# Hybrid layer: gated convolution, four-head matrix memory, gated mixing, feed-forward

A Trainium2 kernel in raw Bass, and a series of changes to it. Each change is traced through the code, then its result is given.

SP streams weight chunks into `wraw`; act copies each into a four-slot ring `whi`, DVE forms the remainder `wlo`, and PE multiplies the high and low parts into two PSUM slots that act and DVE drain. A first loop computes the gated linear unit, a loop over four heads computes scores, state updates and outputs with the four `side` banks as scratch, and later loops do gating, mixing and the feed-forward part. Pool loads per-head rows and states and stores the new states by DMA. Counting semaphores order everything: `hi_done` and `lo_done` for splits, `chunk_done` and `ready` for PE results, `drained` for freed slots, and separate counts for the `side` banks and the DMAs.

## The inputs

The reference program's inputs, by name, type and shape:

~~~text
x_prompt: float32 [1, 512, 1024]
x_sample: float32 [8, 4, 1024]
state_conv: float32 [1, 8, 30, 1024]
state_C: float32 [1, 8, 4, 512, 256]
state_n: float32 [1, 8, 4, 256]
state_m: float32 [1, 8, 4]
g_pre_mix: float32 [1, 1024]
w_in: float32 [1, 1024, 10248]
b_in: float32 [1, 10248]
w_dw: float32 [1, 31, 1024]
b_dw: float32 [1, 1024]
g_cln: float32 [1, 1024]
b_cln: float32 [1, 1024]
w_conv_out: float32 [1, 1024, 1024]
g_mh: float32 [1, 2048]
w_m_out: float32 [1, 2048, 1024]
w_o: float32 [1, 1024, 1024]
g_post_mix: float32 [1, 1024]
g_pre_ff: float32 [1, 1024]
w_ff1: float32 [1, 1024, 4096]
b_ff1: float32 [1, 4096]
w_ff2: float32 [1, 4096, 1024]
b_ff2: float32 [1, 1024]
g_post_ff: float32 [1, 1024]
~~~

## The kernel

This version passes the check below. Parts that the changes do not touch are left out, as marked.

~~~python
import concourse.bass as bass
from concourse import mybir
from contextlib import ExitStack
P = 128
D_MODEL = 1024
KT = D_MODEL // P
SEQ = 512
DEC_B, DEC_T = 8, 4
NS = DEC_B * DEC_T
TT = SEQ + NS
HALF = TT // 2
WIDTH = 31
HIST = WIDTH - 1
SROW = HIST + DEC_T
UCOLS = HIST + SEQ + DEC_B * SROW
HEADS = 4
DV, DK = 512, 256
VT, QT = DV // P, DK // P
ST = SEQ // P
EPS = 1e-6
CHUNK = KT * P
RING = 4
HID = 16
PERHEAD = 2 * QT + 2 * VT
C_GLU = 0
C_HEAD = C_GLU + 2 * KT
C_GATE = C_HEAD + HEADS * PERHEAD
C_CONV = C_GATE + 2 * KT
C_MEM = C_CONV + KT
C_OUT = C_MEM + 2 * KT
C_FF = C_OUT + KT
PERHALF = HID + 2 * KT
N_CHUNKS = C_FF + 2 * PERHALF
USES = ["q0", "q1", "k0", "k1", "v0", "v1", "v2", "v3", "v4", "kts", "kt01", "kt23",
        "o0", "cu0", "cu1", "o1", "cu2", "cu3", "o2", "cu4", "cu5", "o3", "cu6", "cu7",
        "pv0", "pv1", "pv2", "pv3", "cc01", "cc23"]
USES_HEAD = len(USES) // 2
BY_CHUNK = {"q0": 0, "q1": 1, "k0": 2, "k1": 3, "v4": 7, "o0": 8, "o1": 9, "o2": 10, "o3": 11}
BY_SLOT = [[n for n in USES[s::2] if n not in BY_CHUNK] for s in range(2)]
S_HEAD = KT
S_GATE = S_HEAD + HEADS * USES_HEAD
S_CONV = S_GATE + KT
S_MEM = S_CONV + KT // 2
S_OUT = S_MEM + KT // 2
S_FF = S_OUT + KT // 2
S_HALF = HID // 2 + KT // 2
COLS = {}
# ... lines 48 to 53 left out
N_COLS = _at
R_NEGM, R_M, R_WINTER, R_WK, R_DEC = 0, TT, 2 * TT, 2 * TT + NS, 2 * TT + 2 * NS
N_ROW = R_DEC + DEC_B
PT_AT = [0, 512, 896, 1152, 1280]
N_PT = 1280 + NS
ST_AT = [(0, 0), (1, 0), (2, 0), (1, 384), (2, 256)]
DVE_PER_HEAD = 148
class Steps:
    def __init__(self):
        self.n, self.off = 0, 0
    def loop(self, i, per):
        self.start, self.per, self.off = self.n, per, i * per
    def leave(self, turns):
        assert self.n - self.start == self.per, (self.n - self.start, self.per)
        self.n, self.off = self.start + self.per * turns, 0
    def add(self):
        self.n += 1
        return self.off + self.n
def hybrid_layer(nc, xT, wstream, w_gates, cols, b_gates, b_v, w_dw, hist, c_in, n_in, m_in,
                 yT, conv_p, conv_s, c_p, n_p, m_p, c_s, n_s, m_s):
    f32, f32r = mybir.dt.float32, mybir.dt.float32r
    ALU = mybir.AluOpType
    ACT = mybir.ActivationFunctionType
    X = mybir.AxisListType.X
    rows_dram = nc.dram_tensor("head_rows", (HEADS, N_ROW), f32, kind="Internal").ap()
    ctx = ExitStack()
    with ctx:
        cursor = [4224]
        def at(name, shape, dt, where=None):
            size = 4
            for n in shape[1:]:
                size *= n
            size = (size + 31) // 32 * 32
            where_ = cursor[0] if where is None else where
            t = nc.alloc_sbuf_tensor_at(name, shape, dt, offset=where_)
            if where is None:
                cursor[0] += size
            assert max(cursor[0], where_ + size) <= 229344, (name, cursor[0])
            return t
# ... lines 93 to 179 left out
        psum = [ctx.enter_context(nc.psum_tensor(f"product{s}", [P, 2, 512], f32)) for s in range(2)]
        side = ctx.enter_context(nc.psum_tensor("side", [P, 4, 512], f32))
        def tok(ap):
            return ap.rearrange("p (a n) -> p a n", a=2)
        def sem(name):
            return ctx.enter_context(nc.semaphore(name))
# ... lines 186 to 218 left out
        def c(name, j):
            return col[:, bass.ds(COLS[name] + j, 1)]
        def tile(buf, j, lo=0, n=TT):
            return buf[:, bass.ds(j, 1), lo:lo + n]
        def wait_filled(eng, h, name):
            s = USES.index(name) % 2
            if name in BY_CHUNK:
                eng.wait_ge(chunk_done, PERHEAD * h + (C_HEAD + BY_CHUNK[name] + 1))
            else:
                eng.wait_ge(ready[s], len(BY_SLOT[s]) * h + (BY_SLOT[s].index(name) + 1))
            return s
        def wait_drained(eng, h, name):
            n = USES.index(name)
            eng.wait_ge(drained[n % 2], USES_HEAD * h + (S_HEAD + n // 2 + 1))
        def apart(eng):
            eng.nop(nofuse=True)
        def halves(ap):
            return ap.rearrange("p a (s n) -> p (a s) n", s=2)
        def slot(s):
            return psum[s][:, :, 0:HALF]
        @block.sync
        def _(sp):
            stream = wstream.rearrange("(n s) p k m -> n s p k m", s=2)
            sp.dma_start(x0[:, :, :], xT).then_inc(x_in, 16)
            sp.dma_start(col[:, :], cols).then_inc(const_in, 16)
            sp.dma_start(wg[:, :, :], w_gates).then_inc(gate_in, 16)
            sp.dma_start(bg[:, :], b_gates).then_inc(gate_in, 16)
            sp.dma_start(m0[:, :], m_in).then_inc(gate_in, 16)
            for s in range(2):
                sp.dma_start(wraw[:, s, :, :], wstream[s, :, :, :]).then_inc(raw_in[s], 16)
            sp.dma_start(wdw[:, :, :], w_dw).then_inc(const_in, 16)
            sp.dma_start(nold[:, :, :, :], n_in).then_inc(const_in, 16)
            def load(first, last):
                with sp.Fori(first, last) as i:
                    for s in range(2):
                        sp.wait_ge(lo_done, 2 * i + (s - 1))
                        sp.dma_start(wraw[:, s, :, :],
                                     stream[bass.ds(i, 1), s, :, :, :].rearrange("a p k m -> p (a k) m")).then_inc(raw_in[s], 16)
            load(1, (C_OUT + 4) // 2)
            sp.wait_ge(mixed, KT)
            sp.dma_start(sgm[:, :, :], xT).then_inc(x2_in, 16)
            load((C_OUT + 4) // 2, N_CHUNKS // 2)
            for j in range(KT):
                sp.wait_ge(out_ready, j + 1)
                sp.dma_start(yT[:, j, :], y[:, j, :]).then_inc(out_saved, 16)
            sp.wait_ge(out_saved, 16 * KT)
            sp.wait_ge(conv_saved, 16 * 2 * KT)
            sp.wait_ge(small_saved, 16 * 3)
            sp.wait_ge(cst_saved, 16 * 2 * HEADS)
            for s in range(2):
                sp.wait_ge(c_saved[s], 16 * 4 * HEADS)
        @block.gpsimd
        def _(pool):
# ... lines 272 to 293 left out
                               pattern=[[DEC_T, DEC_B]], channel_multiplier=-1).then_inc(pool_step, 1)
            for ct in range(KT):
                dst = u[:, ct, HIST + SEQ:].rearrange("p (b r) -> p b r", r=SROW)[:, :, 0:HIST]
                pool.dma_start(dst, hist[:, ct, :, :]).then_inc(hist_in, 16)
            pool.wait_ge(rows_ready, 1)
            pool.dma_start(rows_dram, rout[:, :]).then_inc(rows_out, 16)
            pool.dma_start(m_p, rout[:, R_M + SEQ - 1:R_M + SEQ]).then_inc(small_saved, 16)
            pool.dma_start(m_s, rout[:, R_M + SEQ:R_M + TT]).then_inc(small_saved, 16)
            pool.wait_ge(rows_out, 16)
            pool.wait_ge(u_done, 2 * KT)
            pool.wait_ge(drained[1], KT)
            pool.wait_ge(hist_in, 16 * KT)
            for ct in range(KT):
                pool.dma_start(conv_p[:, ct, :], u[:, ct, SEQ:SEQ + HIST]).then_inc(conv_saved, 16)
                src = u[:, ct, HIST + SEQ:].rearrange("p (b r) -> p b r", r=SROW)[:, :, DEC_T:SROW]
                pool.dma_start(conv_s[:, ct, :, :], src).then_inc(conv_saved, 16)
            c_in5 = c_in.rearrange("(h b) p k v -> h b p k v", h=HEADS)
            c_s5 = c_s.rearrange("(h b) p k v -> h b p k v", h=HEADS)
            with pool.Fori(0, HEADS) as h:
                pool.wait_ge(head_done, h)
                pool.dma_start(hb[:, :], rows_dram[bass.ds(h, 1), :].broadcast_to([P, N_ROW])).then_inc(hb_in, 16)
                pool.dma_start(bv[:, :], b_v[bass.ds(h, 1), :].broadcast_to([P, DV])).then_inc(bv_in, 16)
                for b in range(2):
                    pool.wait_ge(c_saved[b], 64 * h)
                    pool.dma_start(crg[:, b, :, :], c_in5[bass.ds(h, 1), b, :, :, :].rearrange("a p k v -> p (a k) v")).then_inc(c_loaded[b], 16)
                for b in range(DEC_B):
                    n = USES.index(f"cu{b}")
                    pool.wait_ge(drained[n % 2], USES_HEAD * h + (S_HEAD + n // 2 + 1))
                    apart(pool)
                    pool.dma_start(c_s5[bass.ds(h, 1), b, :, :, :].rearrange("a p k v -> p (a k) v"), crg[:, b % 2, :, :]).then_inc(c_saved[b % 2], 16)
                    if b + 2 < DEC_B:
                        pool.wait_ge(c_saved[b % 2], 64 * h + 16 * (b // 2 + 1))
                        pool.dma_start(crg[:, b % 2, :, :], c_in5[bass.ds(h, 1), b + 2, :, :, :].rearrange("a p k v -> p (a k) v")).then_inc(c_loaded[b % 2], 16)
                for s in range(2):
                    pool.wait_ge(drained[s], USES_HEAD * h + (S_HEAD + USES_HEAD))
                pool.wait_ge(np_used, h + 1)
                pool.dma_start(c_p[bass.ds(h, 1), :, :, :].rearrange("a v p k -> p (a v) k"), cst[:, 0:VT, :]).then_inc(cst_saved, 16)
                pool.dma_start(n_p[bass.ds(h, 1), :], cst[0:1, VT, :]).then_inc(cst_saved, 16)
            pool.wait_ge(nn_ready, 2 * HEADS)
            pool.dma_start(n_s, nnew[:, :, :, :]).then_inc(small_saved, 16)
        @block.scalar
        def _(act):
            def hi(i, per, k):
                act.wait_ge(raw_in[k % 2], 8 * per * i + 16 * (k // 2 + 1))
                if k >= RING - 1:
                    act.wait_ge(chunk_done, per * i + (k - RING + 1))
                act.activation(whi[:, k % RING, :, :], wraw[:, k % 2, :, :], ACT.Copy).then_inc(hi_done, 1)
            def squares(n, j, src, k):
                if not isinstance(n, int) or n >= 2:
                    act.wait_ge(sq_added, n - 1)
                if not isinstance(n, int):
                    apart(act)
                act.activation(fr[:, k:k + 1, :], src, ACT.Square).then_inc(sq_ready, 1)
            def root(n):
                act.wait_ge(ms_ready, n)
                act.activation(rst[:, :], rst[:, :], ACT.Sqrt).then_inc(root_ready, 1)
# ... lines 350 to 352 left out
            act.wait_ge(gate_in, 48)
            act.activation(wghi[:, :, :], wg[:, :, :], ACT.Copy).then_inc(gw_hi, 1)
            root(1)
            for j in range(KT):
                act.wait_ge(tile_ready, j + 1)
                act.activation(tile(ahi, j), fr[:, 2 + j % 2:3 + j % 2, :], ACT.Copy).then_inc(opnd_hi, 1)
            for k in range(RING - 1):
                hi(0, 4, k)
            act.wait_ge(fx_ready, 1)
            act.activation(row["ex"][:, :], row["fg"][:, :], ACT.Abs).then_inc(act_step, 1)
            act.wait_ge(act_step, 1)
            act.activation(row["ex"][:, :], row["ex"][:, :], ACT.Exp, scale=-1.0).then_inc(act_step, 1)
            act.wait_ge(act_step, 2)
            act.activation(row["ex"][:, :], row["ex"][:, :], ACT.Ln, bias=1.0).then_inc(ln_ready, 1)
            act.wait_ge(rex_ready, 3)
            act.activation(rout[:, R_WINTER:N_ROW], rout[:, R_WINTER:N_ROW], ACT.Exp).then_inc(rex_done, 1)
            with act.Fori(0, KT // 2) as i:
                for k in range(4):
                    hi(i, 4, k + 3)
                    if k % 2 == 0:
                        j = 2 * i + k // 2
                        act.wait_ge(chunk_done, 4 * i + k + 1)
                        act.wait_ge(drained[1], j)
                        act.activation(halves(sg[:, :].rearrange("p (a t) -> p a t", a=1)), slot(0), ACT.Sigmoid,
                                       bias=c("b_ug", j)).then_inc(drained[0], 1)
            act.wait_ge(rowT_ready, 1)
            for s in range(ST + 1):
                n = P if s < ST else NS
                act.activation(acol[0:n, s, :], side[0:n, 3, 4 * s:4 * s + 4], ACT.Copy).then_inc(rowT_used, 1)
            act.activation(wkcol[:, :], side[0:NS, 3, 20:24], ACT.Copy).then_inc(rowT_used, 1)
            act.activation(mcol[:, :], side[0:NS, 3, 24:28], ACT.Exp, scale=-1.0).then_inc(rowT_used, 1)
            act.wait_ge(const_in, 48)
            with act.Fori(0, HEADS) as h:
                def use(name):
                    return wait_filled(act, h, name)
                def was_drained(name):
                    wait_drained(act, h, name)
                def split(k):
                    hi(h, PERHEAD, C_HEAD + k)
                split(3)
                split(4)
                act.wait_ge(hb_in, 16 * h + 16)
                act.activation(hb[:, R_M:R_M + SEQ], hb[:, R_M:R_M + SEQ], ACT.Exp, scale=-1.0).then_inc(expm_ready, 1)
                act.wait_ge(ready[1], len(BY_SLOT[1]) * h)
                act.wait_ge(rowT_used, ST + 3)
                act.wait_ge(ready[0], len(BY_SLOT[0]) * h)
                act.wait_ge(np_ready, h)
                act.activation(wkp[:, :], acol[:, 0:ST, bass.ds(h, 1)].rearrange("p s a -> p (s a)"), ACT.Exp,
                               bias=hb[:, R_NEGM + SEQ - 1:R_NEGM + SEQ]).then_inc(wkp_ready, 1)
                for s in range(ST - 1):
                    act.activation(pt[:, PT_AT[s] + P:PT_AT[s] + SEQ - P * s], hb[:, R_NEGM + P * (s + 1):R_NEGM + SEQ],
                                   ACT.Exp, bias=acol[:, s, bass.ds(h, 1)]).then_inc(w_ready, 1)
                split(5)
                s = use("k0")
                act.activation(halves(kT[:, 0:1, :]), slot(s), ACT.Identity, bias=c("b_k", 2 * h)).then_inc(drained[s], 1)
                split(6)
# ... lines 409 to 413 left out
                for s in range(ST):
                    d = pt[:, PT_AT[s]:PT_AT[s] + P]
                    act.activation(d, d, ACT.Exp, bias=acol[:, s, bass.ds(h, 1)]).then_inc(w_ready, 1)
                d = pt[0:NS, PT_AT[ST]:N_PT]
                act.activation(d, d, ACT.Exp, bias=acol[0:NS, ST, bass.ds(h, 1)]).then_inc(w_ready, 1)
                was_drained("v4")
                act.activation(vst[0:NS, :], vtok[0:NS, ST, :], ACT.Copy).then_inc(vs_hi, 1)
                act.activation(vst[64:96, :], vtok[0:NS, ST, :], ACT.Copy).then_inc(vs_all, 1)
                split(8)
                was_drained("kts")
                act.activation(kwh[:, :], kws[:, :], ACT.Copy).then_inc(kh_ready, 1)
                act.wait_ge(wkp_ready, h + 1)
                for half in range(2):
                    s = use(("kt01", "kt23")[half])
                    act.activation(kw[:, 2 * half, :], psum[s][:, 0, 0:DK], ACT.Copy,
                                   scale=wkp[:, 2 * half:2 * half + 1]).then_inc(act_step, 1)
                    act.activation(kw[:, 2 * half + 1, :], psum[s][:, 0, DK:2 * DK], ACT.Copy,
                                   scale=wkp[:, 2 * half + 1:2 * half + 2]).then_inc(drained[s], 1)
                split(9)
                split(10)
                for k in range(VT):
# ... lines 435 to 437 left out
                    if k == 0:
                        act.wait_ge(den_ready, h + 1)
                        act.activation(rden[:, :], side[:, 0, :], ACT.Abs).then_inc(den_abs, 1)
                        act.wait_ge(sden_ready, h + 1)
                        act.activation(sst[:, 0:1], side[0:NS, 2, 0:1], ACT.Abs).then_inc(sden_abs, 1)
                act.wait_ge(hs_ready, h + 1)
                act.activation(hsq[:, :], hs[:, :], ACT.Square, accum_out=sst[:, 2:3]).then_inc(hs_sq, 1)
                for k in range(VT):
                    was_drained(f"pv{k}")
                    if k == 3:
                        act.wait_ge(hsum_ready, 3 * h + 1)
                    dst = sqacc[:, :] if k == 0 else sqh[:, k % 2, :]
                    act.activation(dst, hr[:, k % 2, :], ACT.Square).then_inc(hsq_ready, 1)
                act.wait_ge(cst_saved, 32 * h)
                for half in range(2):
                    s = use(("cc01", "cc23")[half])
                    act.activation(cst[:, 2 * half:2 * half + 2, :].rearrange("p a k -> p (a k)"), psum[s][:, 0, :],
                                   ACT.Copy).then_inc(drained[s], 1)
                act.wait_ge(np_ready, h + 1)
                act.activation(cst[0:1, VT, :], side[0:1, 2, P:P + DK], ACT.Copy).then_inc(np_used, 1)
                act.wait_ge(hs_var, h + 1)
                act.activation(sst[:, 3:4], sst[:, 3:4], ACT.Sqrt).then_inc(hs_std, 1)
                act.wait_ge(var_ready, h + 1)
                act.activation(sqacc[:, :], sqacc[:, :], ACT.Sqrt).then_inc(std_ready, 1)
            act.wait_ge(head_done, HEADS)
            act.wait_ge(cst_saved, 32 * HEADS)
            for s in range(2):
                act.wait_ge(c_saved[s], 64 * HEADS)
            with act.Fori(0, KT // 4) as i:
                for k in range(4):
                    hi(i, 4, C_GATE + k + 3)
                    j = 4 * i + k
                    act.wait_ge(chunk_done, 4 * i + (C_GATE + k + 1))
                    act.activation(halves(tile(sgm, j)), slot(k % 2), ACT.Sigmoid, bias=c("b_gm", j)).then_inc(drained[k % 2], 1)
                    act.wait_ge(xc_ready, j + 1)
                    squares(j + KT, j, tile(u, j), k % 2)
            root(2)
            with act.Fori(0, KT // 4) as i:
                for k in range(4):
                    hi(i, 4, C_GATE + KT + k + 3)
                    j = 4 * i + k
                    act.wait_ge(chunk_done, 4 * i + (C_GATE + KT + k + 1))
                    act.activation(halves(tile(yc, j)), slot(k % 2), ACT.Sigmoid, bias=c("b_gc", j)).then_inc(drained[k % 2], 1)
                    act.wait_ge(cn_ready, j + 1)
# ... lines 482 to 484 left out
                    apart(act)
                    act.activation(tile(bhi, j), tile(u, j), ACT.Copy).then_inc(opnd_hi, 1)
            with act.Fori(0, KT // 4) as i:
                for k in range(4):
                    hi(i, 4, C_CONV + k + 3)
                    if k == 0:
                        act.wait_ge(chunk_done, C_CONV)
                        apart(act)
                    for q in range(2):
                        act.activation(tile(mhi, 8 * i + 2 * k + q), tile(hm, 8 * i + 2 * k + q), ACT.Copy).then_inc(mem_hi, 1)
            with act.Fori(0, KT // 2) as i:
                for k in range(4):
                    hi(i, 4, C_MEM + k + 3)
                    if k % 2 == 1:
                        j = 2 * i + k // 2
                        act.wait_ge(mixed, j + 1)
                        apart(act)
                        act.activation(tile(bhi, j), tile(yc, j), ACT.Copy).then_inc(opnd_hi, 1)
            with act.Fori(0, KT // 4) as i:
                for k in range(4):
                    hi(i, 4, C_OUT + k + 3)
                    j = 4 * i + k
                    act.wait_ge(chunk_done, 4 * i + (C_OUT + k + 1))
                    act.activation(halves(tile(y, j)), slot(k % 2), ACT.Copy).then_inc(drained[k % 2], 1)
                    act.wait_ge(drained[k % 2], 2 * i + (S_OUT + k // 2 + 1))
# ... lines 510 to 529 left out
                def down(i, ks):
                    for k in range(4):
                        if k in ks:
                            hi(i, 4, cf + HID + k + 3)
                        if k % 2 == 1:
                            j = 2 * i + k // 2
                            if f == 0:
                                act.wait_ge(chunk_done, 4 * i + (cf + HID + k + 1))
                                act.activation(halves(tile(sgm, j)), slot(k // 2), ACT.Identity, bias=c("b_ff2", j)).then_inc(drained[k // 2], 1)
                            else:
                                act.wait_ge(drained[k // 2], i + (sf + HID // 2 + 1))
                                squares(4 * KT + j, j, tile(y, j), k // 2)
# ... lines 542 to 548 left out
        def _(dve):
            V = nc.vector
            st = Steps()
            def mark(ins):
                ins.then_inc(dve_step, 1)
                return st.add()
            def lo(i, per, k):
                dve.wait_ge(hi_done, per * i + (k + 1))
                V.tensor_tensor(wlo[:, k % RING, :, :], wraw[:, k % 2, :, :], whi[:, k % RING, :, :].bitcast(f32),
                                ALU.subtract).then_inc(lo_done, 1)
            def add_square(n, k, base=None):
                dve.wait_ge(sq_ready, n + 1)
                if base is None:
                    dve.wait_ge(sq_added, n)
                V.tensor_tensor(sqs[:, :], sqs[:, :], fr[:, k, :], ALU.add).then_inc(sq_added, 1)
            def mean_square(n):
                dve.wait_ge(stat_ready, n)
                V.tensor_scalar(rst[:, :].rearrange("p (a n) -> p a n", a=2), side[:, 0:2, 0:HALF], 1.0 / D_MODEL, EPS,
                                ALU.mult, ALU.add).then_inc(ms_ready, 1)
                dve.wait_ge(root_ready, n)
                dve.wait_ge(dve_step, mark(V.reciprocal(rst[:, :], rst[:, :])))
# ... lines 570 to 642 left out
            with dve.Fori(0, HEADS) as h:
# ... lines 644 to 646 left out
                def use(name):
                    return wait_filled(dve, h, name)
                def was_drained(name):
                    wait_drained(dve, h, name)
                def split(k):
                    lo(h, PERHEAD, C_HEAD + k)
# ... lines 653 to 720 left out
                s = use("kts")
                V.tensor_scalar(kws[:, :], psum[s][0:NS, 0, 0:DK], wkcol[:, hh], None, ALU.mult).then_inc(drained[s], 1)
                dve.wait_ge(kh_ready, h + 1)
                n = mark(V.tensor_tensor(kwl[:, :], kws[:, :], kwh[:, :].bitcast(f32), ALU.subtract))
                for q in range(3):
                    if q == 2:
                        dve.wait_ge(dve_step, n)
                    src = (kwl[:, :] if q == 2 else kwh[:, :].bitcast(f32)).rearrange("s (a k) -> s a k", a=1)
                    V.tensor_tensor(kst[NS * q:NS * (q + 1), :, :], src.broadcast_to([NS, DEC_B, DK]), own3, ALU.mult).then_inc(ops_ready, 1)
                dve.wait_ge(st_ready, 5 * h + 5)
                for s in range(ST + 1):
                    dve.wait_ge(w_ready, 8 * h + ST + s)
                    bank, at_ = ST_AT[s]
                    n_, w_ = (P, SEQ - P * s) if s < ST else (NS, NS)
                    d = pt[0:n_, PT_AT[s]:PT_AT[s] + w_]
                    V.tensor_tensor(d, d, side[0:n_, bank, at_:at_ + w_], ALU.mult).then_inc(pt_ready, 1)
                split(9)
                split(10)
                at_tap = 10
                for k in range(VT):
                    split(11 + k)
                    if k == 0:
                        dve.wait_ge(den_abs, h + 1)
                        dve.wait_ge(expm_ready, h + 1)
                        n = mark(V.tensor_tensor(rden[:, :], rden[:, :], hb[:, R_M:R_M + SEQ], ALU.max))
# ... lines 746 to 758 left out
                dve.wait_ge(dve_step, n2)
                V.tensor_scalar(hs[:, :], side[0:NS, 3, :], sst[:, 1:2], None, ALU.mult).then_inc(hs_ready, 1)
                dve.wait_ge(dve_step, n)
                for k in range(VT):
                    s = use(f"pv{k}")
                    if k >= 2:
                        dve.wait_ge(hsq_ready, VT * h + (k - 1))
                    V.tensor_tensor(hr[:, k % 2, :], psum[s][:, 0, :], rden[:, :], ALU.mult).then_inc(drained[s], 1)
                    if k == 0:
# ... lines 768 to 772 left out
                    if k >= 1:
                        dve.wait_ge(hsq_ready, VT * h + (k + 1))
                        if k >= 2:
                            dve.wait_ge(hsum_ready, 3 * h + (k - 1))
# ... lines 777 to 883 left out
            for f in range(2):
                cf = C_FF + PERHALF * f
                sf = S_FF + S_HALF * f
                with dve.Fori(0, HID // 4) as i:
                    for k in range(4):
                        lo(i, 4, cf + k + 3)
                        n = HID * f + k + 1
                        dve.wait_ge(chunk_done, 4 * i + (cf + k + 1))
                        V.tensor_scalar(halves(fr[:, k % 2:k % 2 + 1, :]), slot(k % 2), c("b_ff1", 4 * i + (HID * f + k)), 0.0,
                                        ALU.add, ALU.max).then_inc(drained[k % 2], 1)
# ... lines 894 to 896 left out
                def down(i, ks):
                    for k in range(4):
                        if k in ks:
                            lo(i, 4, cf + HID + k + 3)
                        if k % 2 == 1 and f == 1:
                            s, j = k // 2, 2 * i + k // 2
                            dve.wait_ge(chunk_done, 4 * i + (cf + HID + k + 1))
                            V.tensor_tensor(halves(tile(y, j)), slot(s), halves(tile(sgm, j)), ALU.add).then_inc(drained[s], 1)
                            dve.wait_ge(sq_ready, j + (4 * KT + 1))
                            dve.wait_ge(sq_added, j + 4 * KT)
                            V.tensor_tensor(sqs[:, :], sqs[:, :], fr[:, s, :], ALU.add).then_inc(sq_added, 1)
# ... lines 908 to 918 left out
        def _(pe):
            def mm(out, lhsT, rhs, start, stop, check=False):
                return pe.matmul(out, lhsT, rhs, start=start, stop=stop, skip_group_check=check)
            def product(s, w, xhi, xlo, first=True, last=True, x_at=0):
                n = 0
                for kt in range(KT):
                    for a, b in ((whi, xhi), (whi, xlo), (wlo, xhi)):
                        for g in range(2):
                            ins = mm(psum[s][:, g, 0:HALF], a[:, w, kt, :], b[:, x_at + kt, HALF * g:HALF * (g + 1)],
                                     first and n == 0, last and n == 3 * KT - 1)
                        n += 1
                return ins
            def ring(i, per, k):
                pe.wait_ge(lo_done, per * i + (k + 1))
                return k % RING
            def free(s, n):
                pe.wait_ge(drained[s], n)
            def column_sums(src, banks):
                for g in range(2):
                    ins = mm(side[:, banks + g, 0:HALF], ones[:, :], src[:, HALF * g:HALF * (g + 1)], True, True)
                return ins
            pe.wait_ge(pool_step, 14)
            pe.wait_ge(const_in, 48)
            pe.wait_ge(sq_added, KT)
            column_sums(sqs, 0).then_inc(stat_ready, 1)
            pe.wait_ge(gw_lo, 1)
            pe.wait_ge(opnd_lo, KT)
            n = 0
            for kt in range(KT):
                for a, b in ((wghi, ahi), (wghi, alo), (wglo, ahi)):
                    for g in range(2):
                        ins = mm(side[0:36, g, 0:HALF], a[:, kt, :], b[:, kt, HALF * g:HALF * (g + 1)], n == 0, n == 3 * KT - 1)
                    n += 1
            ins.then_inc(gates_ready, 1)
            def glu(i, k):
                s, j = k % 2, 2 * i + k // 2
                w = ring(i, 4, k)
                if s == 0:
                    free(0, j)
                else:
                    free(1, j)
                product(s, w, ahi, alo).then_inc(chunk_done, 1)
            with pe.Fori(0, KT // 2) as i:
                for k in range(4):
                    glu(i, k)
            pe.wait_ge(rows_ready, 1)
            for s in range(ST + 1):
                n_ = P if s < ST else NS
                pe.transpose(side[0:n_, 3, 4 * s:4 * s + 4], row["a"][:, P * s:P * s + n_], ident[0:4, 0:4])
            pe.transpose(side[0:NS, 3, 20:24], rout[:, R_WK:R_DEC], ident[0:4, 0:4])
            pe.transpose(side[0:NS, 3, 24:28], rout[:, R_M + SEQ:R_M + TT], ident[0:4, 0:4]).then_inc(rowT_ready, 1)
            with pe.Fori(0, HEADS) as h:
                def use(name):
                    n = USES.index(name)
                    free(n % 2, USES_HEAD * h + (S_HEAD + n // 2))
                    return n % 2
                def was_drained(name):
                    wait_drained(pe, h, name)
                def chunk(name, k):
                    w = ring(h, PERHEAD, C_HEAD + k)
                    s = use(name)
                    product(s, w, ahi, alo).then_inc(chunk_done, 1)
                for k, name in enumerate(("q0", "q1", "k0", "k1")):
                    chunk(name, k)
                for k in range(4):
                    ring(h, PERHEAD, C_HEAD + 4 + k)
                for q in range(ST + 1):
# ... lines 986 to 993 left out
                    if q < ST:
                        ins.then_inc(ready[s], 1)
                    else:
                        ins.then_inc(chunk_done, 4)
                was_drained("k1")
                s = use("kts")
                for kk in range(QT):
                    ins = pe.transpose(psum[s][0:NS, 0, P * kk:P * (kk + 1)], kT[:, kk, SEQ:TT], ident[:, :])
                ins.then_inc(ready[s], 1)
                for half in range(2):
                    s = use(("kt01", "kt23")[half])
                    for q in range(2):
                        for kk in range(QT):
                            t = P * (2 * half + q)
                            ins = pe.transpose(psum[s][:, 0, DK * q + P * kk:DK * q + P * (kk + 1)], kT[:, kk, t:t + P], ident[:, :])
                    ins.then_inc(ready[s], 1)
                was_drained("q0")
                was_drained("q1")
                pe.wait_ge(den_abs, h)
                pe.wait_ge(var_ready, h)
                pe.wait_ge(np_used, h)
                for q in range(ST + 1):
                    bank, at_ = ST_AT[q]
                    n_, w_ = (P, SEQ - P * q) if q < ST else (NS, NS)
                    for kk in range(QT):
                        ins = mm(side[0:n_, bank, at_:at_ + w_], kT[:, kk, P * q:P * q + n_], qT[:, kk, P * q:P * q + w_],
                                 kk == 0, kk == QT - 1)
                    ins.then_inc(st_ready, 1)
                for k in range(VT):
                    chunk(f"o{k}", 8 + k)
                    if k == 0:
                        pe.wait_ge(pt_ready, 5 * h + 5)
                        pe.wait_ge(ops_ready, 8 * h + 8)
                        for q in range(ST):
                            ins = mm(side[:, 0, P * q:SEQ], ones[:, :], pt[:, PT_AT[q]:PT_AT[q] + SEQ - P * q], q == 0, q == ST - 1)
                        ins.then_inc(den_ready, 1)
                        mm(side[0:NS, 2, 0:1], pt[0:NS, PT_AT[ST]:N_PT], ones[0:NS, 0:1], True, False)
                        for kk in range(QT):
                            ins = mm(side[0:NS, 2, 0:1], qn[:, kk, :], ones[:, 0:1], False, kk == QT - 1)
                        ins.then_inc(sden_ready, 1)
                        pe.wait_ge(hst_used, VT * h)
                        apart(pe)
                        mm(side[0:NS, 3, :], pt[0:NS, PT_AT[ST]:N_PT], vtok[0:NS, ST, :], True, False)
                    pe.wait_ge(vs_all, h + 1)
                    for b in (2 * k, 2 * k + 1):
                        pe.wait_ge(c_loaded[b % 2], 64 * h + 16 * (b // 2 + 1))
                        for kk in range(QT):
                            ins = mm(side[0:NS, 3, :], qm[:, kk, NS * b:NS * (b + 1)], crg[:, b % 2, kk, :], False,
                                     b == DEC_B - 1 and kk == QT - 1)
                        if b == DEC_B - 1:
                            ins.then_inc(snum_ready, 1)
                        s = use(f"cu{b}")
                        for kk in range(QT):
                            ins = mm(psum[s][:, kk, :], kst[:, b, P * kk:P * (kk + 1)], vst[:, :], True, True)
                        ins.then_inc(ready[s], 1)
                for k in range(VT):
                    s = use(f"pv{k}")
                    for q in range(ST):
                        ins = mm(psum[s][:, 0, P * q:SEQ], vtok[:, q, P * k:P * (k + 1)], pt[:, PT_AT[q]:PT_AT[q] + SEQ - P * q],
                                 q == 0, q == ST - 1)
                    ins.then_inc(ready[s], 1)
                pe.wait_ge(sden_abs, h + 1)
                for q in range(ST):
                    ins = mm(side[0:1, 2, P:P + DK], ones[:, 0:1], kw[:, q, :], q == 0, q == ST - 1)
                ins.then_inc(np_ready, 1)
                for half in range(2):
                    s = use(("cc01", "cc23")[half])
                    for r in range(2):
                        for q in range(ST):
                            v = P * (2 * half + r)
                            ins = mm(psum[s][:, 0, DK * r:DK * (r + 1)], vtok[:, q, v:v + P], kw[:, q, :], q == 0, q == ST - 1)
                    ins.then_inc(ready[s], 1)
                pe.wait_ge(hsum_ready, 3 * h + 3)
                mm(side[:, 1, :], ones[:, :], sqacc[:, :], True, True).then_inc(ss_ready, 1)
                pe.wait_ge(hs_norm, h + 1)
                apart(pe)
                for k in range(VT):
                    ins = pe.transpose(side[:, 3, NS * k:NS * (k + 1)], hs[:, P * k:P * (k + 1)], ident[0:NS, 0:NS])
                ins.then_inc(hst_ready, 1)
            pe.wait_ge(conv_ready, 1)
            for j in range(KT):
                for g in range(2):
                    ins = mm(side[:, 2 + g, 0:HALF], ones[:, :], u[:, j, HALF * g:HALF * (g + 1)], j == 0, j == KT - 1)
            ins.then_inc(mean_ready, 1)
            def alternate(i, k, c0, s0, xhi, xlo):
                w = ring(i, 4, c0 + k)
                free(k % 2, 2 * i + (s0 + k // 2))
                product(k % 2, w, xhi, xlo).then_inc(chunk_done, 1)
            with pe.Fori(0, KT // 4) as i:
                for k in range(4):
# ... lines 1084 to 1093 left out
            def double(i, k, c0, s0, xhi, xlo):
                w = ring(i, 4, c0 + k)
                s = k // 2
                if k % 2 == 0:
                    free(s, i + s0)
                product(s, w, xhi, xlo, k % 2 == 0, k % 2 == 1, KT * (k % 2)).then_inc(chunk_done, 1)
            pe.wait_ge(mem_lo, 2 * KT)
            with pe.Fori(0, KT // 2) as i:
# ... lines 1102 to 1123 left out
def kernel(x_prompt, x_sample, state_conv, state_C, state_n, state_m, g_pre_mix, w_in, b_in, w_dw, b_dw, g_cln, b_cln,
# ... lines 1125 to 1132 left out
    def chunks(m, rows=0):
        m = m[rows:rows + D_MODEL]
        return m.reshape(KT, P, m.shape[1] // P, P).transpose(2, 1, 0, 3)
# ... lines 1136 to 1171 left out
    for name, a in ins.items():
        arrays["in_" + name] = np.ascontiguousarray(a)
        aps[name] = nc.dram_tensor("in_" + name, a.shape, mybir.dt.float32, kind="ExternalInput").ap()
    for name, shape in outs.items():
        aps[name] = nc.dram_tensor("out_" + name, shape, mybir.dt.float32, kind="ExternalOutput").ap()
# ... lines 1177 to 1188 left out
~~~

## The check

Each version is built for the chip and then run in the instruction-level simulator with its race detector on. The run must end, and the outputs must be finite and agree with the reference within bounds. A version can fail by a data race (a PSUM bank conflict among them), a semaphore race, a deadlock, NaN or inf, wrong values, a read of memory that it has not written, or a refusal by the build. The simulator fills memory that was never written with NaN and refuses most reads of bytes that still belong to an earlier tile.

## Change 1, to the kernel above

This one passes the check and is taken as given; a later change starts from it.

~~~diff
--- before.py
+++ after.py
@@ -310,11 +310,9 @@
             c_in5 = c_in.rearrange("(h b) p k v -> h b p k v", h=HEADS)
             c_s5 = c_s.rearrange("(h b) p k v -> h b p k v", h=HEADS)
             with pool.Fori(0, HEADS) as h:
-                pool.wait_ge(head_done, h)
                 pool.dma_start(hb[:, :], rows_dram[bass.ds(h, 1), :].broadcast_to([P, N_ROW])).then_inc(hb_in, 16)
                 pool.dma_start(bv[:, :], b_v[bass.ds(h, 1), :].broadcast_to([P, DV])).then_inc(bv_in, 16)
                 for b in range(2):
-                    pool.wait_ge(c_saved[b], 64 * h)
                     pool.dma_start(crg[:, b, :, :], c_in5[bass.ds(h, 1), b, :, :, :].rearrange("a p k v -> p (a k) v")).then_inc(c_loaded[b], 16)
                 for b in range(DEC_B):
                     n = USES.index(f"cu{b}")
@@ -329,13 +327,17 @@
                 pool.wait_ge(np_used, h + 1)
                 pool.dma_start(c_p[bass.ds(h, 1), :, :, :].rearrange("a v p k -> p (a v) k"), cst[:, 0:VT, :]).then_inc(cst_saved, 16)
                 pool.dma_start(n_p[bass.ds(h, 1), :], cst[0:1, VT, :]).then_inc(cst_saved, 16)
+                for s in range(2):
+                    pool.wait_ge(c_saved[s], 64 * h + 64)
+                pool.wait_ge(cst_saved, 32 * h + 32)
+                pool.wait_ge(head_done, h + 1)
             pool.wait_ge(nn_ready, 2 * HEADS)
             pool.dma_start(n_s, nnew[:, :, :, :]).then_inc(small_saved, 16)
         @block.scalar
         def _(act):
             def hi(i, per, k):
                 act.wait_ge(raw_in[k % 2], 8 * per * i + 16 * (k // 2 + 1))
-                if k >= RING - 1:
+                if k >= RING:
                     act.wait_ge(chunk_done, per * i + (k - RING + 1))
                 act.activation(whi[:, k % RING, :, :], wraw[:, k % 2, :, :], ACT.Copy).then_inc(hi_done, 1)
             def squares(n, j, src, k):
@@ -372,9 +374,12 @@
                     if k % 2 == 0:
                         j = 2 * i + k // 2
                         act.wait_ge(chunk_done, 4 * i + k + 1)
-                        act.wait_ge(drained[1], j)
+                        if k > 0:
+                            act.wait_ge(drained[1], j)
                         act.activation(halves(sg[:, :].rearrange("p (a t) -> p a t", a=1)), slot(0), ACT.Sigmoid,
                                        bias=c("b_ug", j)).then_inc(drained[0], 1)
+                act.wait_ge(drained[1], 2 * i + 2)
+                act.wait_ge(chunk_done, 4 * i + 4)
             act.wait_ge(rowT_ready, 1)
             for s in range(ST + 1):
                 n = P if s < ST else NS
@@ -393,10 +398,7 @@
                 split(4)
                 act.wait_ge(hb_in, 16 * h + 16)
                 act.activation(hb[:, R_M:R_M + SEQ], hb[:, R_M:R_M + SEQ], ACT.Exp, scale=-1.0).then_inc(expm_ready, 1)
-                act.wait_ge(ready[1], len(BY_SLOT[1]) * h)
                 act.wait_ge(rowT_used, ST + 3)
-                act.wait_ge(ready[0], len(BY_SLOT[0]) * h)
-                act.wait_ge(np_ready, h)
                 act.activation(wkp[:, :], acol[:, 0:ST, bass.ds(h, 1)].rearrange("p s a -> p (s a)"), ACT.Exp,
                                bias=hb[:, R_NEGM + SEQ - 1:R_NEGM + SEQ]).then_inc(wkp_ready, 1)
                 for s in range(ST - 1):
@@ -448,7 +450,6 @@
                         act.wait_ge(hsum_ready, 3 * h + 1)
                     dst = sqacc[:, :] if k == 0 else sqh[:, k % 2, :]
                     act.activation(dst, hr[:, k % 2, :], ACT.Square).then_inc(hsq_ready, 1)
-                act.wait_ge(cst_saved, 32 * h)
                 for half in range(2):
                     s = use(("cc01", "cc23")[half])
                     act.activation(cst[:, 2 * half:2 * half + 2, :].rearrange("p a k -> p (a k)"), psum[s][:, 0, :],
@@ -953,12 +954,12 @@
             def glu(i, k):
                 s, j = k % 2, 2 * i + k // 2
                 w = ring(i, 4, k)
-                if s == 0:
-                    free(0, j)
-                else:
-                    free(1, j)
+                if not isinstance(i, int) or j > 0:
+                    free(s, j)
                 product(s, w, ahi, alo).then_inc(chunk_done, 1)
-            with pe.Fori(0, KT // 2) as i:
+            for k in range(4):
+                glu(0, k)
+            with pe.Fori(1, KT // 2) as i:
                 for k in range(4):
                     glu(i, k)
             pe.wait_ge(rows_ready, 1)
~~~

## Change 2, on top of change 1

~~~diff
--- before.py
+++ after.py
@@ -313,6 +313,7 @@
                 pool.dma_start(hb[:, :], rows_dram[bass.ds(h, 1), :].broadcast_to([P, N_ROW])).then_inc(hb_in, 16)
                 pool.dma_start(bv[:, :], b_v[bass.ds(h, 1), :].broadcast_to([P, DV])).then_inc(bv_in, 16)
                 for b in range(2):
+                    pool.wait_ge(c_saved[b], 64 * h)
                     pool.dma_start(crg[:, b, :, :], c_in5[bass.ds(h, 1), b, :, :, :].rearrange("a p k v -> p (a k) v")).then_inc(c_loaded[b], 16)
                 for b in range(DEC_B):
                     n = USES.index(f"cu{b}")
@@ -337,7 +338,7 @@
         def _(act):
             def hi(i, per, k):
                 act.wait_ge(raw_in[k % 2], 8 * per * i + 16 * (k // 2 + 1))
-                if k >= RING:
+                if k >= RING - 1:
                     act.wait_ge(chunk_done, per * i + (k - RING + 1))
                 act.activation(whi[:, k % RING, :, :], wraw[:, k % 2, :, :], ACT.Copy).then_inc(hi_done, 1)
             def squares(n, j, src, k):
@@ -954,12 +955,12 @@
             def glu(i, k):
                 s, j = k % 2, 2 * i + k // 2
                 w = ring(i, 4, k)
-                if not isinstance(i, int) or j > 0:
-                    free(s, j)
+                if s == 0:
+                    free(0, j)
+                else:
+                    free(1, j)
                 product(s, w, ahi, alo).then_inc(chunk_done, 1)
-            for k in range(4):
-                glu(0, k)
-            with pe.Fori(1, KT // 2) as i:
+            with pe.Fori(0, KT // 2) as i:
                 for k in range(4):
                     glu(i, k)
             pe.wait_ge(rows_ready, 1)
@@ -1010,9 +1011,6 @@
                     ins.then_inc(ready[s], 1)
                 was_drained("q0")
                 was_drained("q1")
-                pe.wait_ge(den_abs, h)
-                pe.wait_ge(var_ready, h)
-                pe.wait_ge(np_used, h)
                 for q in range(ST + 1):
                     bank, at_ = ST_AT[q]
                     n_, w_ = (P, SEQ - P * q) if q < ST else (NS, NS)
@@ -1032,8 +1030,6 @@
                         for kk in range(QT):
                             ins = mm(side[0:NS, 2, 0:1], qn[:, kk, :], ones[:, 0:1], False, kk == QT - 1)
                         ins.then_inc(sden_ready, 1)
-                        pe.wait_ge(hst_used, VT * h)
-                        apart(pe)
                         mm(side[0:NS, 3, :], pt[0:NS, PT_AT[ST]:N_PT], vtok[0:NS, ST, :], True, False)
                     pe.wait_ge(vs_all, h + 1)
                     for b in (2 * k, 2 * k + 1):
~~~

The change restores the `c_saved` wait before the `crg` loads, the earlier `hi` guard and the single `glu` loop, and removes four semaphore waits and a nop from PE's head loop. Two things are to be checked: whether score matmuls into `side` banks 0 to 2 follow the previous head's reads there, and whether the first matmul into bank 3 follows the readers counted by `hst_used`.

In head h−1 act runs both `ACT.Abs` reads of banks 0 and 2 and the `np_used` copy from bank 2, and passes `act.wait_ge(var_ready, h + 1)`, there the count h that guards bank 1. In head h act drains `k0` with an increment of `drained[0]`. PE reaches the scores only after `use("kt01")`, which is `drained[0] >= 15h + 13`: 15h + 8 from earlier plus `q0`, `k0`, `v0`, `v2`, `v4`. The `k0` copy has then finished, and the Trainium skill's PSUM page makes ScalarE and VectorE strictly FIFO, so act's head h−1 work has too. DVE's score reads were covered by `pt_ready >= 5h` in PE's previous head.

The first matmul into bank 3 stands after `pe.wait_ge(pt_ready, 5 * h + 5)`. DVE's score loop adds five per head, so its fifth multiply of head h is complete, and that one waited for `w_ready >= 8h + 8`, act's eighth of head h. DVE and act are the only engines able to read PSUM, and both are past head h−1, including the reads that `hst_used` counts.

Verdict: it passes the check.

Result: the version passed the check.

## Change 3, to the kernel above

~~~diff
--- before.py
+++ after.py
@@ -231,7 +231,7 @@
             n = USES.index(name)
             eng.wait_ge(drained[n % 2], USES_HEAD * h + (S_HEAD + n // 2 + 1))
         def apart(eng):
-            eng.nop(nofuse=True)
+            eng.wait_ge(const_in, 48)
         def halves(ap):
             return ap.rearrange("p a (s n) -> p (a s) n", s=2)
         def slot(s):
@@ -300,8 +300,7 @@
             pool.dma_start(m_p, rout[:, R_M + SEQ - 1:R_M + SEQ]).then_inc(small_saved, 16)
             pool.dma_start(m_s, rout[:, R_M + SEQ:R_M + TT]).then_inc(small_saved, 16)
             pool.wait_ge(rows_out, 16)
-            pool.wait_ge(u_done, 2 * KT)
-            pool.wait_ge(drained[1], KT)
+            pool.wait_ge(u_done, KT)
             pool.wait_ge(hist_in, 16 * KT)
             for ct in range(KT):
                 pool.dma_start(conv_p[:, ct, :], u[:, ct, SEQ:SEQ + HIST]).then_inc(conv_saved, 16)
@@ -335,7 +334,7 @@
         def _(act):
             def hi(i, per, k):
                 act.wait_ge(raw_in[k % 2], 8 * per * i + 16 * (k // 2 + 1))
-                if k >= RING - 1:
+                if k >= RING:
                     act.wait_ge(chunk_done, per * i + (k - RING + 1))
                 act.activation(whi[:, k % RING, :, :], wraw[:, k % 2, :, :], ACT.Copy).then_inc(hi_done, 1)
             def squares(n, j, src, k):
@@ -366,6 +365,12 @@
             act.activation(row["ex"][:, :], row["ex"][:, :], ACT.Ln, bias=1.0).then_inc(ln_ready, 1)
             act.wait_ge(rex_ready, 3)
             act.activation(rout[:, R_WINTER:N_ROW], rout[:, R_WINTER:N_ROW], ACT.Exp).then_inc(rex_done, 1)
+            act.wait_ge(rowT_ready, 1)
+            for s in range(ST + 1):
+                n = P if s < ST else NS
+                act.activation(acol[0:n, s, :], side[0:n, 3, 4 * s:4 * s + 4], ACT.Copy).then_inc(rowT_used, 1)
+            act.activation(wkcol[:, :], side[0:NS, 3, 20:24], ACT.Copy).then_inc(rowT_used, 1)
+            act.activation(mcol[:, :], side[0:NS, 3, 24:28], ACT.Exp, scale=-1.0).then_inc(rowT_used, 1)
             with act.Fori(0, KT // 2) as i:
                 for k in range(4):
                     hi(i, 4, k + 3)
@@ -375,12 +380,6 @@
                         act.wait_ge(drained[1], j)
                         act.activation(halves(sg[:, :].rearrange("p (a t) -> p a t", a=1)), slot(0), ACT.Sigmoid,
                                        bias=c("b_ug", j)).then_inc(drained[0], 1)
-            act.wait_ge(rowT_ready, 1)
-            for s in range(ST + 1):
-                n = P if s < ST else NS
-                act.activation(acol[0:n, s, :], side[0:n, 3, 4 * s:4 * s + 4], ACT.Copy).then_inc(rowT_used, 1)
-            act.activation(wkcol[:, :], side[0:NS, 3, 20:24], ACT.Copy).then_inc(rowT_used, 1)
-            act.activation(mcol[:, :], side[0:NS, 3, 24:28], ACT.Exp, scale=-1.0).then_inc(rowT_used, 1)
             act.wait_ge(const_in, 48)
             with act.Fori(0, HEADS) as h:
                 def use(name):
@@ -727,8 +726,8 @@
                         dve.wait_ge(dve_step, n)
                     src = (kwl[:, :] if q == 2 else kwh[:, :].bitcast(f32)).rearrange("s (a k) -> s a k", a=1)
                     V.tensor_tensor(kst[NS * q:NS * (q + 1), :, :], src.broadcast_to([NS, DEC_B, DK]), own3, ALU.mult).then_inc(ops_ready, 1)
-                dve.wait_ge(st_ready, 5 * h + 5)
                 for s in range(ST + 1):
+                    dve.wait_ge(st_ready, 5 * h + s + 1)
                     dve.wait_ge(w_ready, 8 * h + ST + s)
                     bank, at_ = ST_AT[s]
                     n_, w_ = (P, SEQ - P * s) if s < ST else (NS, NS)
~~~

The change makes `apart` a `const_in` wait, lowers Pool's `u_done` threshold and drops its `drained[1]` wait, relaxes `hi`, moves act's `rowT_ready` block before the chunk loop, and splits DVE's `st_ready` wait per tile. Two things are to be checked: whether `conv_p` and `conv_s` are saved only after `u` is complete, and whether `rowT_ready` can be signalled before act runs the chunk loop.

The kernel holds Pool at `u_done >= 16` and `drained[1] >= 8`; the diff leaves `u_done >= 8`. `hist_in` counts only the DMAs into the 30 history columns of each decode row. Half of the sixteen signals go unwaited when all eight tiles of `u` are saved, so `conv_p` and `conv_s` can race with the writes. That needs `u_done` to reach 8.

Act now stops at `act.wait_ge(rowT_ready, 1)` after three `hi` calls, so `hi_done` is 3. PE raises `rowT_ready` only after sixteen `glu` calls. Chunk 0 takes slot 0 on `free(0, 0)` and chunk 1 takes slot 1 on `free(1, 0)`. Chunk 2 has s = 0, j = 1 and needs `drained[0] >= 1`, which comes from the Sigmoid in act's chunk loop, behind act's wait. DVE's `lo` for chunk 3 needs `hi_done >= 4`, given by `hi(0, 4, 3)` in the same loop.

Act waits for PE, PE and DVE wait for act, and Pool stays at `u_done`. The saves are never issued, and the head loop with its split `st_ready` wait is never entered, so the deadlock comes first.

Verdict: it deadlocks.

Result: the version deadlocked.

~~~text
DeadlockException: Deadlock detected!
simulate(): machine quiescent with 48 timeline(s) still parked — deadlock:
  core 0 I-1934: parked on SemWait { wait: SyncWait { sync_type: semaphore, id: 118, ant_name: Some("hi_done"), wait_mode: sem_ge_reg, wait_value: None, wait_reg: Some("DVE_tmp_1931") }, receive_overhead_ns: 7 }
  core 0 I-1936: parked on DeviceAcquire { device: Engine { engine: DVE, component: WAIT_STAGE }, role: OTHER, parts: DeviceParts { mask: 65535, mode: 0 } }
  core 0 I-248: parked on SemWait { wait: SyncWait { sync_type: semaphore, id: 148, ant_name: Some("u_done"), wait_mode: sem_ge_imm, wait_value: Some(8), wait_reg: None }, receive_overhead_ns: 8 }
[cut]
~~~

## Change 4, to the kernel above

~~~diff
--- before.py
+++ after.py
@@ -231,7 +231,7 @@
             n = USES.index(name)
             eng.wait_ge(drained[n % 2], USES_HEAD * h + (S_HEAD + n // 2 + 1))
         def apart(eng):
-            eng.nop(nofuse=True)
+            eng.wait_ge(const_in, 48)
         def halves(ap):
             return ap.rearrange("p a (s n) -> p (a s) n", s=2)
         def slot(s):
@@ -335,7 +335,7 @@
         def _(act):
             def hi(i, per, k):
                 act.wait_ge(raw_in[k % 2], 8 * per * i + 16 * (k // 2 + 1))
-                if k >= RING - 1:
+                if k >= RING:
                     act.wait_ge(chunk_done, per * i + (k - RING + 1))
                 act.activation(whi[:, k % RING, :, :], wraw[:, k % 2, :, :], ACT.Copy).then_inc(hi_done, 1)
             def squares(n, j, src, k):
@@ -366,6 +366,12 @@
             act.activation(row["ex"][:, :], row["ex"][:, :], ACT.Ln, bias=1.0).then_inc(ln_ready, 1)
             act.wait_ge(rex_ready, 3)
             act.activation(rout[:, R_WINTER:N_ROW], rout[:, R_WINTER:N_ROW], ACT.Exp).then_inc(rex_done, 1)
+            act.wait_ge(rowT_ready, 1)
+            for s in range(ST + 1):
+                n = P if s < ST else NS
+                act.activation(acol[0:n, s, :], side[0:n, 3, 4 * s:4 * s + 4], ACT.Copy).then_inc(rowT_used, 1)
+            act.activation(wkcol[:, :], side[0:NS, 3, 20:24], ACT.Copy).then_inc(rowT_used, 1)
+            act.activation(mcol[:, :], side[0:NS, 3, 24:28], ACT.Exp, scale=-1.0).then_inc(rowT_used, 1)
             with act.Fori(0, KT // 2) as i:
                 for k in range(4):
                     hi(i, 4, k + 3)
@@ -375,12 +381,6 @@
                         act.wait_ge(drained[1], j)
                         act.activation(halves(sg[:, :].rearrange("p (a t) -> p a t", a=1)), slot(0), ACT.Sigmoid,
                                        bias=c("b_ug", j)).then_inc(drained[0], 1)
-            act.wait_ge(rowT_ready, 1)
-            for s in range(ST + 1):
-                n = P if s < ST else NS
-                act.activation(acol[0:n, s, :], side[0:n, 3, 4 * s:4 * s + 4], ACT.Copy).then_inc(rowT_used, 1)
-            act.activation(wkcol[:, :], side[0:NS, 3, 20:24], ACT.Copy).then_inc(rowT_used, 1)
-            act.activation(mcol[:, :], side[0:NS, 3, 24:28], ACT.Exp, scale=-1.0).then_inc(rowT_used, 1)
             act.wait_ge(const_in, 48)
             with act.Fori(0, HEADS) as h:
                 def use(name):
@@ -727,8 +727,8 @@
                         dve.wait_ge(dve_step, n)
                     src = (kwl[:, :] if q == 2 else kwh[:, :].bitcast(f32)).rearrange("s (a k) -> s a k", a=1)
                     V.tensor_tensor(kst[NS * q:NS * (q + 1), :, :], src.broadcast_to([NS, DEC_B, DK]), own3, ALU.mult).then_inc(ops_ready, 1)
-                dve.wait_ge(st_ready, 5 * h + 5)
                 for s in range(ST + 1):
+                    dve.wait_ge(st_ready, 5 * h + s + 1)
                     dve.wait_ge(w_ready, 8 * h + ST + s)
                     bank, at_ = ST_AT[s]
                     n_, w_ = (P, SEQ - P * s) if s < ST else (NS, NS)
~~~

The change makes `apart` wait on `const_in`, relaxes the `chunk_done` guard in `hi`, moves act's `rowT_ready` block ahead of its first chunk loop, and splits DVE's `st_ready` wait per tile. Two things are to be checked: whether PE can reach the `rowT_ready` increment with only the chunks act has split by then, and whether each `whi` slot is rewritten only after its product completes.

Before the moved block act has run `hi` for `range(RING - 1)`, so `hi_done` is 3, and it stops at `act.wait_ge(rowT_ready, 1)`. PE raises `rowT_ready` on the last transpose after its `glu` loop of sixteen chunks. Chunk 0 goes into slot 0 on `free(0, 0)`, chunk 1 into slot 1 on `free(1, 0)`. Chunk 2 has s = 0, j = 1 and waits for `drained[0] >= 1`. That increment is on act's first Sigmoid, inside the loop behind act's wait. DVE cannot split chunk 3 either: `lo` needs `hi_done >= 4`, and `hi(0, 4, 3)` is in that loop. Act waits for PE, PE for act, DVE for act, and Pool stays at `u_done >= 16`.

The relaxed guard is a second fault. `hi(1, 4, 3)` overwrites chunk 3 in `whi` slot 3, whose product is complete at `chunk_done` 4, while act's strongest earlier wait, in `hi(0, 4, 6)`, asks for 3. The split `st_ready` wait is a third: DVE may read `side` bank 1 while PE writes score tile 3 there. Both lie beyond act's first stop, so the deadlock is met first.

Verdict: it deadlocks.

Result: the version deadlocked.

~~~text
DeadlockException: Deadlock detected!
simulate(): machine quiescent with 48 timeline(s) still parked — deadlock:
  core 0 I-1935: parked on SemWait { wait: SyncWait { sync_type: semaphore, id: 118, ant_name: Some("hi_done"), wait_mode: sem_ge_reg, wait_value: None, wait_reg: Some("DVE_tmp_1932") }, receive_overhead_ns: 7 }
  core 0 I-1937: parked on DeviceAcquire { device: Engine { engine: DVE, component: WAIT_STAGE }, role: OTHER, parts: DeviceParts { mask: 65535, mode: 0 } }
  core 0 I-249: parked on SemWait { wait: SyncWait { sync_type: semaphore, id: 148, ant_name: Some("u_done"), wait_mode: sem_ge_imm, wait_value: Some(16), wait_reg: None }, receive_overhead_ns: 8 }
[cut]
~~~
